# Near-window fetch from a smaller DRAM scratch with a clamped start, and a later unpack of the far half of the first window set, around the start of block 1

A Trainium2 kernel in Tile, reviewed for correctness before it was run.

## The reference

~~~python
import numpy as np
def setup_inputs():
    num_nodes, in_features, out_features = 4096, 64, 64
    num_edges = 50000
    n_heads = 4
    return {
        "x": np.random.randn(num_nodes, in_features).astype(np.float32),
        "edge_index": np.random.randint(0, num_nodes, (2, num_edges)).astype(np.int32),
        "weight": np.random.randn(n_heads, in_features, out_features).astype(np.float32) * 0.02,
        "att_src": np.random.randn(n_heads, out_features).astype(np.float32) * 0.02,
        "att_dst": np.random.randn(n_heads, out_features).astype(np.float32) * 0.02,
    }
def reference(x: np.ndarray, edge_index: np.ndarray, weight: np.ndarray,
              att_src: np.ndarray, att_dst: np.ndarray) -> np.ndarray:
    num_nodes, in_features = x.shape
    n_heads, _, out_features = weight.shape
    x_proj = np.zeros((n_heads, num_nodes, out_features), dtype=np.float32)
    for h in range(n_heads):
        x_proj[h] = x @ weight[h]
    src_nodes = edge_index[0]
    dst_nodes = edge_index[1]
    num_edges = len(src_nodes)
    edge_scores = np.zeros((n_heads, num_edges), dtype=np.float32)
    for h in range(n_heads):
        src_att = np.sum(x_proj[h, src_nodes] * att_src[h], axis=-1)
        dst_att = np.sum(x_proj[h, dst_nodes] * att_dst[h], axis=-1)
        edge_scores[h] = src_att + dst_att
    edge_scores = np.where(edge_scores > 0, edge_scores, 0.2 * edge_scores)
    output = np.zeros((n_heads, num_nodes, out_features), dtype=np.float32)
    for h in range(n_heads):
        for i in range(num_edges):
            dst = dst_nodes[i]
            src = src_nodes[i]
            output[h, dst] += np.exp(edge_scores[h, i]) * x_proj[h, src]
    for h in range(n_heads):
        for dst in range(num_nodes):
            edges_to_dst = np.where(dst_nodes == dst)[0]
            if len(edges_to_dst) > 0:
                total = np.sum(np.exp(edge_scores[h, edges_to_dst]))
                output[h, dst] /= (total + 1e-8)
    return output.transpose(1, 0, 2).reshape(num_nodes, -1).astype(np.float32)
import numpy as _np_drawn
_drawn = setup_inputs
def setup_inputs():
    _np_drawn.random.seed(189195722)
    return _drawn()
~~~

## The kernel before

This version passed the check below.

~~~python
import dataclasses
from contextlib import ExitStack
import numpy as np
import concourse.bass as bass
import concourse.tile as tile
from concourse import mybir
from concourse._compat import with_exitstack
from concourse.masks import make_identity
P = 128
ALPHA = 0.2
F32 = mybir.dt.float32
BF16 = mybir.dt.bfloat16
I32 = mybir.dt.int32
OP = mybir.AluOpType
ACTF = mybir.ActivationFunctionType
AX = mybir.AxisListType.X
PSUM = bass.MemoryType.PSUM
L = 512
RUN = 8
NR = P // RUN
RL = RUN * L
RUN1 = 4
NEAR = 64
SETS = RUN // RUN1 * 2
W1 = L // SETS
W2 = 128
BD = 128
FINE = 2
KPAD = float(1 << 24)
def av(a, off, *dims):
    return dataclasses.replace(a, offset=a.offset + off, ap=[list(a.ap[0])] + [list(d) for d in dims])
@with_exitstack
def kernel_body(ctx: ExitStack, tc: tile.TileContext, x: bass.AP, edge_index: bass.AP,
                         weight: bass.AP, att_src: bass.AP, att_dst: bass.AP, out: bass.AP):
    nc = tc.nc
    V, S, G, T = nc.vector, nc.scalar, nc.gpsimd, nc.tensor
    N, Din = x.shape
    H, _, Dout = weight.shape
    E = edge_index.shape[1]
    NB = N // P
    ND = -(-N // BD)
    NI = -(-ND // 8)
    SG = N // NR
    C = H * Dout
    CW = C + H
    XC = Din + 2 * H
    assert (N, Din, H, Dout) == (4096, 64, 4, 64)
    E0, rem = divmod(E, P)
    EL = E0 + (rem > 0)
    assert EL <= L
    t64 = edge_index.tensor
    ei = dataclasses.replace(t64, shape=[t64.shape[0], t64.shape[1], 2], dtype=I32).ap()
    skey1 = nc.dram_tensor("gat_sorted1", (1, P * L + W1), F32).ap()
    skey2 = nc.dram_tensor("gat_sorted2", (1, P * L + W2), I32).ap()
    near2 = nc.dram_tensor("gat_near2", (1, (NR - 1) * L + RL + W2), I32).ap()
    bin_dram = nc.dram_tensor("gat_bins", (8 * NI, NR, 2, W2), BF16).ap()
    cst = ctx.enter_context(tc.tile_pool(name="cst", bufs=1))
    order = ExitStack()
    order.enter_context(tc.manual_schedule())
    eS = cst.tile([P, EL, 2], I32)
    eD = cst.tile([P, EL, 2], I32)
    EH = EL // 2
    for e in (slice(0, EH), slice(EH, E0)):
        for t, k, eng in ((eS, 0, nc.sync), (eD, 1, nc.scalar)):
            eng.dma_start(out=t[:, e, :], in_=ei[k, 0:P * E0, :].rearrange("(p e) c -> p e c", p=P)[:, e, :])
    if rem:
        r0 = rem // 32 * 32
        V.memset(eS[r0:P, E0, :], N)
        V.memset(eD[r0:P, E0, :], 0)
        for t, k, eng in ((eS, 0, nc.sync), (eD, 1, nc.scalar)):
            eng.dma_start(out=t[0:rem, E0, :], in_=ei[k, P * E0:E, :])
    pidx = cst.tile([P, 1], I32)
    G.iota(pidx[:], pattern=[[1, 1]], base=0, channel_multiplier=1)
    io = cst.tile([P, P], I32)
    G.iota(io[:], pattern=[[1, P]], base=0, channel_multiplier=0)
    ident = cst.tile([P, P], F32)
    make_identity(nc, ident[:])
    def bits(name, shift, mask):
        i = cst.tile([P, 1], I32, name=f"{name}_i")
        f = cst.tile([P, 1], F32, name=f"{name}_f")
        V.tensor_scalar(out=i[:], in0=pidx[:], scalar1=shift, scalar2=mask, op0=OP.logical_shift_right,
                        op1=OP.bitwise_and)
        G.tensor_copy(out=f[:], in_=i[:])
        return f
    sj = []
    for j in range(3):
        f = bits(f"b{j}", j, 1)
        G.tensor_scalar(out=f[:], in0=f[:], scalar1=-2.0, scalar2=1.0, op0=OP.mult, op1=OP.add)
        sj.append(f)
    sig4 = cst.tile([P, 1], F32)
    G.tensor_tensor(out=sig4[:], in0=sj[0][:], in1=sj[1][:], op=OP.mult)
    sig8 = cst.tile([P, 1], F32)
    G.tensor_tensor(out=sig8[:], in0=sig4[:], in1=sj[2][:], op=OP.mult)
    ioF = cst.tile([P, P], F32)
    V.tensor_copy(out=ioF[:], in_=io[:])
    nb1 = cst.tile([P, NR + 1], F32)
    V.tensor_scalar(out=nb1[:], in0=ioF[:, 0:NR + 1], scalar1=-float(SG), scalar2=0.5, op0=OP.mult, op1=OP.add)
    p8 = bits("p8", 3, 15)
    p4 = bits("p4", 2, 31)
    p16 = bits("p16", 4, 7)
    pm16 = bits("pm16", 0, 15)
    pm8 = bits("pm8", 0, 7)
    eps = cst.tile([P, 1], F32)
    G.memset(eps[:], 1e-8)
    ones = cst.tile([P, 1], F32)
    G.memset(ones[:], 1.0)
    goff = cst.tile([P, 1], F32)
    G.tensor_scalar(out=goff[:], in0=p8[:], scalar1=-float(SG * N), scalar2=None, op0=OP.mult)
    nb2 = cst.tile([P, ND + 1], F32)
    G.tensor_scalar(out=nb2[:], in0=ioF[:, 0:ND + 1], scalar1=-float(BD * SG), scalar2=-float(N * SG), op0=OP.mult,
                    op1=OP.max)
    G.tensor_scalar(out=nb2[:], in0=nb2[:], scalar1=0.5, scalar2=None, op0=OP.add)
    pF = cst.tile([P, 2], F32)
    G.tensor_copy(out=pF[:, 0:1], in_=pidx[:])
    G.tensor_scalar(out=pF[:, 1:2], in0=pF[:, 0:1], scalar1=float(P), scalar2=None, op0=OP.add)
    off1 = cst.tile([P, SETS], F32)
    for i in range(SETS):
        G.tensor_scalar(out=off1[:, i:i + 1], in0=pm8[:], scalar1=float(RUN1 * L), scalar2=float(8 * i * RUN1 * L),
                        op0=OP.mult, op1=OP.add)
    off2 = cst.tile([P, 1], F32)
    G.tensor_scalar(out=off2[:], in0=pm16[:], scalar1=float(RL), scalar2=None, op0=OP.mult)
    near = cst.tile([NEAR, 1], F32)
    G.tensor_scalar(out=near[:], in0=pm16[0:NEAR], scalar1=float(L - RL), scalar2=None, op0=OP.mult)
    boff = cst.tile([P, NI], F32)
    pg = cst.tile([P, 1], F32)
    G.tensor_scalar(out=pg[:], in0=pm16[:], scalar1=-float(N), scalar2=None, op0=OP.mult)
    for i in range(NI):
        G.tensor_scalar(out=boff[:, i:i + 1], in0=p16[:], scalar1=-float(BD), scalar2=-float(8 * i * BD),
                        op0=OP.mult, op1=OP.add)
        G.tensor_tensor(out=boff[:, i:i + 1], in0=boff[:, i:i + 1], in1=pg[:], op=OP.add)
    m16 = cst.tile([P, 16], F32)
    G.tensor_scalar(out=m16[:], in0=ioF[:, 0:16], scalar1=p8[:, 0:1], scalar2=None, op0=OP.is_equal)
    m8 = cst.tile([P, 8], F32)
    G.tensor_scalar(out=m8[:], in0=ioF[:, 0:8], scalar1=p16[:, 0:1], scalar2=None, op0=OP.is_equal)
    sel1 = cst.tile([P, SETS, P], F32)
    for i in range(SETS):
        G.tensor_scalar(out=sel1[:, i, :], in0=av(ioF[:], 8 * i, [0, 16], [1, 8]), scalar1=p4[:, 0:1], scalar2=None,
                        op0=OP.is_equal)
    sel2 = cst.tile([P, P], F32)
    G.tensor_scalar(out=sel2[:], in0=av(ioF[:], 0, [0, 8], [1, 16]), scalar1=p8[:, 0:1], scalar2=None,
                    op0=OP.is_equal)
    pad = cst.tile([1, W1], F32)
    G.memset(pad[:], KPAD)
    nc.gpsimd.dma_start(out=skey1[0:1, P * L:P * L + W1], in_=pad[:])
    padi = cst.tile([1, W2], I32)
    G.tensor_copy(out=padi[:], in_=pad[:, 0:W2])
    nc.gpsimd.dma_start(out=skey2[0:1, P * L:P * L + W2], in_=padi[:])
    identb = cst.tile([P, P], BF16)
    xa = cst.tile([P, NB, XC], BF16)
    AB = P + 2 * H
    adb = cst.tile([P, ND, AB], BF16)
    Wbd = cst.tile([P, 2, P], F32)
    wi1 = cst.tile([P, SETS], I32)
    ws1 = cst.tile([P, SETS], F32)
    we1 = cst.tile([P, SETS], F32)
    ws2 = cst.tile([P, NI], F32)
    we2 = cst.tile([P, NI], F32)
    over = cst.tile([1, 1], I32)
    long = cst.tile([P, 1], F32)
    most = cst.tile([1, 2], I32)
    class Sorter:
        def __init__(self, pool):
            self.a = [None, pool.tile([P, L], F32, name="sA"), pool.tile([P, L], F32, name="sB")]
            self.y = pool.tile([P, L], F32, name="sY")
            self.z = pool.tile([P, L], F32, name="sZ")
        def begin(self, first):
            self.a[0] = first
            self.cur = 0
        def step(self):
            s = self.a[self.cur]
            self.cur = 2 if self.cur == 1 else 1
            return s, self.a[self.cur]
        def flip(self, k, width=L, at=0):
            s, d = self.step()
            h = 1 << (k - 1)
            n = width >> k
            V.tensor_tensor(out=av(d[:], at, [2 * h, n], [1, h]), in0=av(s[:], at, [2 * h, n], [1, h]),
                            in1=av(s[:], at + 2 * h - 1, [2 * h, n], [-1, h]), op=OP.min)
            V.tensor_tensor(out=av(d[:], at + h, [2 * h, n], [1, h]), in0=av(s[:], at + h, [2 * h, n], [1, h]),
                            in1=av(s[:], at + h - 1, [2 * h, n], [-1, h]), op=OP.max)
        def half(self, j, width=L, to=None, at=0):
            s, d = self.step()
            d = to or d
            h = 1 << j
            n = width >> (j + 1)
            for o, op in ((0, OP.min), (h, OP.max)):
                V.tensor_tensor(out=av(d[:], at + o, [2 * h, n], [1, h]), in0=av(s[:], at, [2 * h, n], [1, h]),
                                in1=av(s[:], at + h, [2 * h, n], [1, h]), op=op)
        def pairs(self, alone):
            k = 8
            was = self.cur
            for at in (0, L // 2):
                self.cur = was
                self.flip(k, L // 2, at)
                for j in range(k - 2, k - 1 - alone, -1):
                    self.half(j, L // 2, at=at)
            for j in range(k - 1 - alone, -1, -1):
                self.half(j)
        def opposed(self, j):
            s, d = self.step()
            h = 1 << j
            n = L >> (j + 1)
            for o, op in ((0, OP.min), (h, OP.max)):
                V.scalar_tensor_tensor(out=av(d[:], o, [2 * h, n], [1, h]), in0=av(s[:], h, [2 * h, n], [1, h]),
                                       scalar=-1.0, in1=av(s[:], 0, [2 * h, n], [1, h]), op0=OP.mult, op1=op)
        def rows(self, first, n=L):
            w8 = -(-n // 8) * 8
            w128 = n // 128 * 128 if n % 128 <= 8 else L
            for k in range(first, 10):
                w = w8 if k <= 3 else w128 if k <= 7 else L
                self.flip(k, w)
                for j in range(k - 2, -1, -1):
                    self.half(j, w if k <= 7 or j > 6 else w128 if j > 2 else w8)
                if k == 3:
                    kept = self.cur
                if k == 7 and first <= 3:
                    assert self.cur == kept
        def turn(self):
            s, d = self.step()
            V.transpose(out=d[:], in_=s[:])
        def runs(self, size, to=None, fine=0, between=()):
            sig, levels = (sig4, 2) if size == 4 else (sig8, 3)
            s, d = self.step()
            V.stream_shuffle(out=self.z[:], in_=s[:], mask=[p ^ 1 for p in range(32)])
            V.tensor_scalar(out=self.y[:], in0=s[:], scalar1=sig[:, 0:1], scalar2=None, op0=OP.mult)
            V.scalar_tensor_tensor(out=d[:], in0=av(self.z[:], L - 1, [-1, L]), scalar=sig[:, 0:1], in1=self.y[:],
                                   op0=OP.mult, op1=OP.min)
            s, d = self.step()
            V.tensor_scalar(out=d[:], in0=s[:], scalar1=sj[0][:, 0:1], scalar2=None, op0=OP.mult)
            for j in range(8, -1, -1):
                self.half(j)
            for m in range(1, levels):
                self.turn()
                self.opposed(m)
                for j in range(m - 1, -1, -1):
                    self.half(j)
                self.turn()
                end = m == levels - 1
                last = fine if end else 0
                todo = list(between if end else ())
                for j in range(8, last - 1, -1):
                    self.half(j, to=to if end and j == last else None)
                    if todo:
                        todo.pop(0)(self.a[self.cur])
                assert not todo
            return to or self.a[self.cur]
    def store(skey, t):
        nc.sync.dma_start(out=skey[0, 0:P * L].rearrange("(p e) -> p e", p=P), in_=t[:])
    def below(pool, v, n, nbnd, nt, room):
        sgn = pool.tile([P, room + 1], F32, name="sgn")
        G.memset(sgn[:, 0:1], float(n))
        junk = pool.tile([P, n], F32, name="junk")
        for b in range(1, nt + 1):
            S.activation(out=junk[:], in_=v, func=ACTF.Sign, bias=nbnd[:, b:b + 1], scale=1.0,
                         accum_out=sgn[:, b:b + 1])
        if room > nt:
            S.copy(out=sgn[:, nt + 1:room + 1], in_=av(sgn[:], nt, [0, room - nt]))
        return sgn
    def counts(pp, sgn, nt, sels):
        ps = pp.tile([P, len(sels), nt + 1], F32, name="cnt_ps")
        for i, sel in enumerate(sels):
            T.matmul(out=ps[:, i, :], lhsT=sel, rhs=sgn[:], start=(i == 0), stop=True, skip_group_check=True)
        return ps
    def bounds(pool, ps):
        cnt = pool.tile([P, SETS, NR + 1], F32, name="cnt")
        pick = [pool.tile([P, SETS, NR], F32, name=f"pick{o}") for o in range(2)]
        sum = [pool.tile([P, SETS], F32, name=f"sum{o}") for o in range(2)]
        sides = (ws1, we1)
        steps = [lambda: V.tensor_scalar(out=cnt[:], in0=ps[:], scalar1=-0.5, scalar2=RUN1 * EL / 2, op0=OP.mult,
                                         op1=OP.add)]
        for f in (lambda o: V.tensor_tensor(out=pick[o][:], in0=cnt[:, :, o:o + NR],
                                            in1=av(m16[:], 0, [0, SETS], [1, NR]), op=OP.mult),
                  lambda o: V.tensor_reduce(out=sum[o][:], in_=pick[o][:], axis=AX, op=OP.add),
                  lambda o: V.tensor_tensor(out=sides[o][:], in0=sum[o][:], in1=off1[:], op=OP.add)):
            steps += [lambda f=f, o=o: f(o) for o in range(2)]
        steps.append(lambda: V.tensor_copy(out=wi1[:], in_=ws1[:]))
        return [lambda keys, f=f: f() for f in steps]
    class Stretches:
        def __init__(self, pool, ps):
            self.ps = ps
            self.cnt = pool.tile([P, 8 * NI + 1], F32, name="cnt")
            self.pick = [pool.tile([P, NI, 8], F32, name=f"pick{o}") for o in range(2)]
            self.sum = [pool.tile([P, NI], F32, name=f"sum{o}") for o in range(2)]
            self.at = [pool.tile([P, NI], I32, name=f"at{o}") for o in range(2)]
            self.to = [pool.tile([P, NI], I32, name=f"to{o}") for o in range(2)]
        def count(self):
            V.tensor_scalar(out=self.cnt[:], in0=self.ps[:, 0, :], scalar1=-0.5, scalar2=RUN * L / 2, op0=OP.mult,
                            op1=OP.add)
        def steps(self, o):
            up = o * ((1 << FINE) - 1)
            return (lambda: V.tensor_tensor(out=self.pick[o][:], in0=av(self.cnt[:], o, [8, NI], [1, 8]),
                                            in1=av(m8[:], 0, [0, NI], [1, 8]), op=OP.mult),
                    lambda: V.tensor_reduce(out=self.sum[o][:], in_=self.pick[o][:], axis=AX, op=OP.add),
                    lambda: V.tensor_scalar(out=self.at[o][:], in0=self.sum[o][:], scalar1=off2[:, 0:1],
                                            scalar2=float(up), op0=OP.add, op1=OP.add),
                    lambda: V.tensor_scalar(out=self.to[o][:], in0=self.at[o][:], scalar1=FINE, scalar2=FINE,
                                            op0=OP.logical_shift_right, op1=OP.logical_shift_left))
        def rest(self):
            return list(self.steps(1)) + [lambda t=t, i=i: V.tensor_copy(out=t[:], in_=i[:])
                                          for t, i in ((ws2, self.to[0]), (we2, self.to[1]))]
    def longest(pool, pp, k):
        ws, we = ((ws1, we1), (ws2, we2))[k]
        ps = pp.tile([1, P], F32, name=f"mx_ps{k}")
        mx = pool.tile([P, ws.shape[1]], F32, name=f"mx{k}")
        V.tensor_tensor(out=mx[:], in0=we[:], in1=ws[:], op=OP.subtract)
        mx1 = pool.tile([P, 1], F32, name=f"mxr{k}")
        V.tensor_reduce(out=mx1[:], in_=mx[:], axis=AX, op=OP.max)
        T.transpose(out=ps[:], in_=mx1[:], identity=ident[:])
        V.tensor_reduce(out=most[:, k:k + 1], in_=ps[:], axis=AX, op=OP.max)
    def excess(pool):
        d = pool.tile([P, SETS + NI], F32, name="over_d")
        mx = pool.tile([P, 1], F32, name="over_m")
        assert W1 == W2
        return [lambda: V.tensor_tensor(out=d[:, 0:SETS], in0=we1[:], in1=ws1[:], op=OP.subtract),
                lambda: V.tensor_tensor(out=d[:, SETS:SETS + NI], in0=we2[:], in1=ws2[:], op=OP.subtract),
                lambda: V.tensor_reduce(out=mx[:], in_=d[:], axis=AX, op=OP.max),
                lambda: V.tensor_scalar(out=long[:], in0=mx[:], scalar1=float(W1), scalar2=None, op0=OP.is_gt)]
    def room(k, n):
        return nc.values_load(most[0:1, k:k + 1], min_val=0, max_val=RUN * n,
                              skip_runtime_bounds_check_because="a count of a run's edges")
    def fetch(pool, skey, start, n, to, what):
        w = start.shape[1]
        if start.dtype == I32:
            wi = start
        else:
            wi = pool.tile([P, w], I32, name=f"wi{what}")[:]
            V.tensor_copy(out=wi, in_=start)
        for i in range(w):
            G.indirect_dma_start(out=to[:, i * n:(i + 1) * n], out_offset=None, in_=skey[:, :],
                                 in_offset=bass.IndirectOffsetOnAxis(ap=wi[:, i:i + 1], axis=1))
    def group(pool, pp, start, between=(), busy=None):
        fetch(pool, skey1, start, W1, raw, 1)
        kr = pool.tile([P, L], F32, name="kr")
        S.activation(out=kr[:], in_=raw[:], func=ACTF.Identity, bias=goff[:, 0:1])
        sgn = below(pool, kr[:], L, nb2, ND, 8 * NI)
        so.begin(raw)
        so.pairs(5)
        so.rows(9)
        st = Stretches(pool, counts(pp, sgn, 8 * NI, [sel2[:]]))
        if between:
            busy(32)
        ki = pool.tile([P, L], I32, name="ki")
        quiet = lambda keys: None
        so.runs(RUN, ki, FINE, [lambda keys: st.count(), *(between or (quiet, quiet)),
                                *(lambda keys, f=f: f() for f in st.steps(0))])
        if between:
            nc.sync.dma_start(out=near2[0, 0:NR * L].rearrange("(g e) -> g e", g=NR),
                              in_=ki[:].rearrange("(g r) e -> g r e", g=NR)[:, 0])
        store(skey2, ki)
        return st
    def tables(pr, pps, pp1):
        S.copy(out=identb[:], in_=ident[:])
        xf = pr.tile([P, NB, Din], F32)
        nc.scalar.dma_start(out=xf[:], in_=x.rearrange("(b p) d -> p b d", p=P))
        wS = pr.tile([Din, H, Dout], F32)
        nc.scalar.dma_start(out=wS[:], in_=weight.rearrange("h c o -> c h o"))
        attbd = pr.tile([P, 2, 4], F32)
        G.memset(attbd[:], 0.0)
        for h in range(H):
            for k, a in enumerate((att_src, att_dst)):
                nc.gpsimd.dma_start(out=attbd[(h % 2) * 64:(h % 2) * 64 + 64, h // 2, 2 * k + h % 2:2 * k + h % 2 + 1],
                                    in_=a[h:h + 1, :].rearrange("a o -> o a"))
        G.memset(Wbd[:], 0.0)
        for h in range(H):
            hh = h % 2
            nc.gpsimd.dma_start(out=Wbd[hh * 64:hh * 64 + 64, h // 2, hh * 64:hh * 64 + 64], in_=weight[h, :, :])
        uv = pr.tile([Din, 2, H], F32)
        for i in range(2):
            ps = pps.tile([P, Din], F32, tag="pp")
            T.transpose(out=ps[:], in_=wS[:, 2 * i:2 * i + 2, :], identity=ident[0:Din, 0:Din])
            wT = pr.tile([P, Din], F32, name=f"wT{i}")
            S.copy(out=wT[:], in_=ps[:])
            ps2 = pps.tile([Din, 4], F32, tag="pp")
            T.matmul(out=ps2[:], lhsT=wT[:], rhs=attbd[:, i, :], start=True, stop=True)
            S.copy(out=uv[:, :, 2 * i:2 * i + 2], in_=av(ps2[:], 0, [2, 2], [1, 2]))
        S.copy(out=xa[:, :, 2 * H:XC], in_=xf[:])
        xT = pr.tile([Din, N], F32)
        place = lambda n: 2 * n % N + 2 * n // N
        for q in range(NB // 4):
            ps = pps.tile([Din, 4, P], F32, tag="pp")
            for i in range(4):
                T.transpose(out=ps[:, i, :], in_=xf[:, 4 * q + i, :], identity=ident[:])
            S.copy(out=av(xT[:], place(4 * q * P), [2, 4 * P]), in_=av(ps[:], 0, [1, 4 * P]))
        for k, (n, nodes, to) in enumerate(((NB, lambda b: av(xT[:], place(b * P), [2, P]), xa[:, :, 0:2 * H]),
                                            (ND, lambda b: xT[:, b * BD:(b + 1) * BD], adb[:, :, P:AB]))):
            ps = pp1.tile([P, n, H], F32, name=f"at_ps{k}")
            for b in range(n):
                T.matmul(out=ps[:, b, :], lhsT=nodes(b), rhs=uv[:, k, :], start=(b == 0), stop=True,
                         skip_group_check=True)
            S.copy(out=to[:, :, 0:H], in_=ps[:])
            S.mul(out=to[:, :, H:2 * H], in_=ps[:], mul=ALPHA)
        S.copy(out=adb[:, :, 0:P], in_=av(identb[:], 0, [0, ND], [1, P]))
    NT = NR
    AW = 2 * BD + H
    CH = ((0, 6), (6, 6), (12, 4))
    S0 = P + 2 * H
    XW = 208
    PW = 256
    class Windows:
        def __init__(self, pool, start, close=False):
            self.win = pool.tile([P, NI, W2], I32, name="win")
            self.close = self.win
            if close:
                self.close = pool.tile([NEAR, 1, W2], I32, name="close")
                at = pool.tile([NEAR, 1], I32, name="close_at")
                G.tensor_scalar(out=at[:], in0=start[0:NEAR, 0:1], scalar1=near[:, 0:1], scalar2=None, op0=OP.add)
                fetch(pool, near2, at[:], W2, self.close[:, 0], 2)
            self.t = pool.tile([P, NI, 2, W2], I32, name="t")
            self.tb = pool.tile([P, NI, 2, W2], BF16, name="tb")
            fetch(pool, skey2, start, W2, self.win[:].rearrange("p i e -> p (i e)"), 2)
        def unpack(self, i, p0=0, p1=P):
            t, tb = self.t[p0:p1, i], self.tb[p0:p1, i]
            win = (self.close if p1 == NEAR else self.win)[p0:p1, i]
            V.tensor_scalar(out=t[:, 1, :], in0=win, scalar1=SG - 1, scalar2=None, op0=OP.bitwise_and)
            V.tensor_scalar(out=t[:, 0, :], in0=win, scalar1=8, scalar2=None, op0=OP.logical_shift_right)
            e = G if i or p0 else V
            e.tensor_copy(out=tb[:, 1, :], in_=t[:, 1, :])
            e.tensor_scalar(out=tb[:, 0, :], in0=t[:, 0, :], scalar1=boff[p0:p1, i:i + 1], scalar2=None, op0=OP.add)
            nc.sync.dma_start(out=bin_dram[8 * i + p0 // NR:8 * i + p1 // NR].rearrange("b g k e -> (b g) k e"), in_=tb)
    class Blocks:
        def __init__(self, ctx, sink):
            pool = lambda **kw: ctx.enter_context(tc.tile_pool(**kw))
            self.bcp = pool(name="bc", bufs=4)
            self.bp = pool(name="blk", bufs=2)
            self.wp = pool(name="wvs", bufs=1)
            self.psx = pool(name="ps_x", bufs=2, space=PSUM)
            self.psa = pool(name="ps_a", bufs=1, space=PSUM)
            self.sink = sink
            self.bc, self.oh, self.ex, self.xs, self.wv, self.val = ({} for _ in range(6))
        def load(self, b, parts=((0, NT),)):
            if b < ND:
                t = self.bcp.tile([P, 2 * NT * W2], BF16, name="bc")
                for t0, n in parts:
                    nc.sync.dma_start(out=t[:, t0 * PW:(t0 + n) * PW],
                                      in_=dataclasses.replace(bin_dram[b], offset=bin_dram[b].offset + t0 * PW,
                                                              ap=[[0, P], [1, n * PW]]))
                self.bc[b] = t
        def spread(self, b, c, tb, row, copy):
            if c == 0:
                self.bc[b] = self.bcp.tile([P, 2 * NT * W2], BF16, name="bc")
            t0, n = CH[c]
            ps = self.psx.tile([P, CH[0][1], PW], F32, name="ps")
            for i in range(n):
                T.matmul(out=ps[:, i, :], lhsT=av(identb[:], row(t0 + i), [0, P]), rhs=tb, start=(i % 2 == 0),
                         stop=True, skip_group_check=True)
            copy(out=self.bc[b][:, t0 * PW:(t0 + n) * PW], in_=av(ps[:], 0, [1, n * PW]))
        def onehot(self, b, t0=0, nt=NT, halves=(0, 1)):
            if b >= ND:
                return
            if t0 == 0 and halves[0] == 0:
                self.oh[b] = self.bp.tile([P, 3 * NT * W2], BF16, name="oh")
            oh, bc = self.oh[b], self.bc[b]
            for i in halves:
                if i == 0:
                    e = slice(2 * t0 * W2, 2 * (t0 + nt) * W2)
                    V.tensor_scalar(out=oh[:, e], in0=bc[:, e], scalar1=pF[:, 0:1], scalar2=None, op0=OP.is_equal)
                else:
                    V.tensor_scalar(out=av(oh[:], (2 * NT + t0) * W2, [W2, nt], [1, W2]),
                                    in0=av(bc[:], (2 * t0 + 1) * W2, [2 * W2, nt], [1, W2]),
                                    scalar1=pF[:, 1:2], scalar2=None, op0=OP.is_equal)
        def gather(self, b, c):
            if b >= ND:
                return
            oh = self.oh[b]
            if c == 0:
                self.ex[b] = self.bp.tile([P, 2, H, NT, 2], BF16, name="ex")
                self.xs[b] = self.bp.tile([P, NT, XW], BF16, name="xs")
            ex, xs = self.ex[b], self.xs[b]
            t0, n = CH[c]
            ps = self.psx.tile([P, CH[0][1], PW], F32, name="ps")
            hot = lambda k: oh[:, k * W2:(k + 1) * W2]
            for i in range(n):
                t = t0 + i
                T.matmul(out=ps[:, i, P:P + XC], lhsT=hot(2 * t + 1), rhs=xa[:, 2 * t, :], start=(i % 2 == 0),
                         stop=False, skip_group_check=True)
                T.matmul(out=ps[:, i, 0:S0], lhsT=hot(2 * t), rhs=adb[:, b, :], start=False, stop=False,
                         skip_group_check=True)
            for i in range(n):
                t = t0 + i
                T.matmul(out=ps[:, i, P:P + XC], lhsT=hot(2 * NT + t), rhs=xa[:, 2 * t + 1, :], start=False, stop=True,
                         skip_group_check=True)
            S.activation(out=av(ex[:], 2 * t0, [2, n], [2 * NT, 2 * H], [1, 2]),
                         in_=av(ps[:], P, [PW, n], [1, 2 * H], [0, 2]), func=ACTF.Exp)
            S.copy(out=xs[:, t0:t0 + n, 0:P + XC], in_=ps[:, 0:n, 0:P + XC])
            if c == len(CH) - 1:
                self.oh.pop(b), self.bc.pop(b)
        def weights(self, b):
            if b >= ND:
                return
            ex = self.ex.pop(b)
            wv = self.bp.tile([P, H, NT, 2], BF16, name="wv")
            V.tensor_tensor(out=wv[:], in0=ex[:, 0], in1=ex[:, 1], op=OP.max)
            self.wv[b] = [(wv, 0, NT)]
        def values(self, b, parts=1):
            xs, (wv, _, _) = self.xs[b], self.wv[b][0]
            val = self.bp.tile([P, NT, C], BF16, name="val")
            for h, nh, t, n in ((0, 2, 0, NT), (2, 1, 0, 12), (3, 1, 0, 12), (2, 1, 12, 4),
                                (3, 1, 12, 4)) if parts > 1 else ((0, H, 0, NT),):
                V.tensor_tensor(out=av(val[:], h * Dout + t * C, [Dout, nh], [C, n], [1, Din]),
                                in0=av(xs[:], S0 + t * XW, [0, nh], [XW, n], [1, Din]),
                                in1=av(wv[:], h * 2 * NT + 2 * t, [2, nh * n], [0, Din // 2], [1, 2]), op=OP.mult)
            self.val[b] = val
        def product(self, b, c):
            t0, n = CH[c]
            xs, ex = self.xs[b], self.ex[b]
            if c == 0:
                self.wv[b] = []
                self.val[b] = self.bp.tile([P, NT, C], BF16, name="val")
            wv = self.wp.tile([P, H, n, 2], BF16, name=f"wv{c}")
            V.tensor_tensor(out=wv[:], in0=ex[:, 0, :, t0:t0 + n], in1=ex[:, 1, :, t0:t0 + n], op=OP.max)
            self.wv[b].append((wv, t0, n))
            V.tensor_tensor(out=av(self.val[b][:], t0 * C, [Dout, H], [C, n], [1, Din]),
                            in0=av(xs[:], S0 + t0 * XW, [0, H], [XW, n], [1, Din]),
                            in1=av(wv[:], 0, [2, H * n], [0, Din // 2], [1, 2]), op=OP.mult)
            if c == len(CH) - 1:
                self.ex.pop(b)
        def sums(self, b, k, told=False):
            xs = self.xs[b]
            apart = b == ND - 1 and self.sink.apart
            if k < 0:
                self.acc = self.psa.tile([P, AW + 1], F32, name="acc")
                self.to = [self.acc[:, i * BD:(i + 1) * BD] for i in range(2)]
                if apart:
                    self.to = [self.psx.tile([P, CH[0][1], PW], F32, name="ps")[:, 0, 0:BD] for i in range(2)]
                for wv, t0, n in self.wv.pop(b):
                    for t in range(t0, t0 + n):
                        T.matmul(out=self.acc[:, 2 * BD:AW], lhsT=xs[:, t, 0:P],
                                 rhs=av(wv[:], 2 * (t - t0), [2 * n, H]), start=(t == 0), stop=(t == NT - 1),
                                 skip_group_check=True)
                if told:
                    T.matmul(out=self.acc[0:1, AW:AW + 1], lhsT=long[:], rhs=ones[:], start=False, stop=True,
                             skip_group_check=True)
                    V.tensor_scalar(out=over[:], in0=self.acc[0:1, AW:AW + 1], scalar1=0.5, scalar2=None, op0=OP.is_gt)
                if apart:
                    self.sink.take(b, self.acc[:, 2 * BD:AW], 2 * BD)
                return
            val = self.val[b]
            for t in range(NT):
                T.matmul(out=self.to[k], lhsT=val[:, t, k * P:(k + 1) * P], rhs=xs[:, t, 0:BD],
                         start=apart and t == 0, stop=(t == NT - 1), skip_group_check=True)
            if apart:
                self.sink.take(b, self.to[k], k * BD)
            elif k == 1:
                self.sink.take(b, self.acc[:, 0:AW])
            if k == 1:
                self.val.pop(b), self.xs.pop(b)
        def start(self):
            for c in range(len(CH)):
                self.gather(0, c)
            self.onehot(1)
            self.weights(0)
        def run(self, first=0, also={}, told=False):
            for b in range(first, ND):
                self.load(b + 4)
                if b not in self.val:
                    self.values(b, 2 if b == ND - 1 else 1)
                self.gather(b + 1, 0)
                if b:
                    self.sink.project(b - 1)
                self.sums(b, -1, told and b == 4)
                self.gather(b + 1, 1)
                self.gather(b + 1, 2)
                if b:
                    self.sink.invert(b - 1)
                self.onehot(b + 2, halves=(0,))
                self.weights(b + 1)
                self.onehot(b + 2, halves=(1,))
                if b:
                    self.sink.give(b - 1)
                self.sums(b, 0)
                self.sums(b, 1)
                if b in also:
                    also[b]()
            self.sink.project(ND - 1)
            self.sink.invert(ND - 1)
            self.sink.give(ND - 1, 2)
    class Finish:
        def __init__(self, ctx):
            self.apart = True
            self.aT, self.den = {}, {}
            self.fp = ctx.enter_context(tc.tile_pool(name="fin", bufs=2))
            self.psf = ctx.enter_context(tc.tile_pool(name="ps_f", bufs=1, space=PSUM))
        def take(self, b, acc, at=0):
            n = acc.shape[-1]
            if n in (AW, H):
                self.den[b] = self.fp.tile([P, AW], F32, name="aT")
            t = self.den[b]
            if n == AW:
                S.copy(out=t[:, 0:2 * BD], in_=acc[:, 0:2 * BD])
                self.aT[b] = [t[:, k * BD:k * BD + P] for k in range(2)]
            elif n != H:
                part = self.fp.tile([P, n], F32, name=f"part{at}")
                S.copy(out=part[:], in_=acc)
                self.aT.setdefault(b, []).append(part[:])
            if n in (AW, H):
                S.activation(out=t[:, 2 * BD:AW], in_=acc[:, n - H:n], func=ACTF.Identity, bias=eps[:, 0:1])
        def project(self, b):
            self.pf = self.psf.tile([P, C], F32, name="pf")
            for k, t in enumerate(self.aT.pop(b)):
                T.matmul(out=self.pf[0:t.shape[-1], k * P:(k + 1) * P], lhsT=t, rhs=Wbd[:, k, :],
                         start=(k == 0), stop=True, skip_group_check=True)
        def invert(self, b):
            self.inv = self.fp.tile([P, H], F32, name="inv")
            V.reciprocal(out=self.inv[:], in_=self.den.pop(b)[:, 2 * BD:AW])
        def give(self, b, parts=1):
            res = self.fp.tile([P, H, Dout], F32, name="res")
            nh = H // parts
            for k, eng in zip(range(parts), (nc.sync, nc.scalar)):
                h = slice(k * nh, (k + 1) * nh)
                V.tensor_tensor(out=res[:, h], in0=av(self.pf[:], k * nh * Dout, [Dout, nh], [1, Dout]),
                                in1=av(self.inv[:], k * nh, [1, nh], [0, Dout]), op=OP.mult)
                eng.dma_start(out=out.rearrange("(c b a) e -> b a c e", c=2, b=ND)[b, :, :, k * nh * Dout:(k + 1) * nh * Dout],
                              in_=res[:, h].rearrange("p h o -> p (h o)"))
    class Total:
        def __init__(self, total):
            self.apart = False
            self.total = total
        def take(self, b, acc):
            V.tensor_tensor(out=self.total[:, b, :], in0=acc, in1=self.total[:, b, :], op=OP.add)
        def project(self, b):
            pass
        def invert(self, b):
            pass
        def give(self, b, parts=1):
            pass
    def advance(pool, ws, we, w, what):
        n = ws.shape[1]
        at = pool.tile([P, n], F32, name=f"at{what}")
        gone = pool.tile([P, n], F32, name=f"gone{what}")
        V.tensor_tensor(out=gone[:], in0=ws[:], in1=we[:], op=OP.is_ge)
        V.tensor_scalar(out=at[:], in0=ws[:], scalar1=-1.0, scalar2=float(P * L), op0=OP.mult, op1=OP.add)
        V.tensor_tensor(out=at[:], in0=at[:], in1=gone[:], op=OP.mult)
        V.tensor_tensor(out=at[:], in0=at[:], in1=ws[:], op=OP.add)
        V.tensor_scalar(out=ws[:], in0=ws[:], scalar1=float(w), scalar2=None, op0=OP.add)
        return at
    key = cst.tile([P, L], F32)
    raw = cst.tile([P, L], F32)
    so = Sorter(cst)
    first = ExitStack()
    so1 = first.enter_context(tc.tile_pool(name="sort1", bufs=1))
    pr = first.enter_context(tc.tile_pool(name="pre", bufs=1))
    with tc.tile_pool(name="pps", bufs=2, space=PSUM) as pps, tc.tile_pool(name="pp1", bufs=1, space=PSUM) as pp1:
        sli = so1.tile([P, EL], I32)
        uF = so1.tile([P, EL], F32)
        dF = so1.tile([P, EL], F32)
        kF = so1.tile([P, EL], F32)
        so.begin(key)
        for t in (key, so.a[2]):
            V.memset(t[:, EL:L], KPAD)
        sgn = below(so1, av(eS[:], 0, [2, EL]), EL, nb1, NR, NR)
        for e, n in ((0, EH), (EH, EL - EH)):
            src = av(eS[:], 2 * e, [2, n])
            dst = av(eD[:], 2 * e, [2, n])
            c = slice(e, e + n)
            V.tensor_scalar(out=sli[:, c], in0=src, scalar1=2 * N - SG, scalar2=None, op0=OP.bitwise_and)
            V.tensor_scalar(out=dF[:, c], in0=dst, scalar1=float(N // 2), scalar2=-float((N - 1) * SG), op0=OP.is_ge,
                            op1=OP.mult)
            V.scalar_tensor_tensor(out=uF[:, c], in0=sli[:, c], scalar=float(N - 1), in1=src, op0=OP.mult, op1=OP.add)
            V.scalar_tensor_tensor(out=kF[:, c], in0=dst, scalar=float(2 * SG), in1=dF[:, c], op0=OP.mult, op1=OP.add)
            V.tensor_tensor(out=key[:, c], in0=uF[:, c], in1=kF[:, c], op=OP.add)
        cps = counts(pp1, sgn, NR, [sel1[:, i, :] for i in range(SETS)])
        tables(pr, pps, pp1)
        so.rows(1, EL)
        store(skey1, so.runs(RUN1, between=bounds(so1, cps)))
    with first as st:
        so2 = st.enter_context(tc.tile_pool(name="sort2", bufs=1))
        blocks = Blocks(st, Finish(st))
        class Lent:
            def tile(self, shape, dt, name):
                return blocks.sink.psf.tile(shape, dt, name=name, tag="pf")
        def busy(n):
            t = blocks.psa.tile([P, L], F32, name="warm", tag="acc")
            for i in range(n):
                T.matmul(out=t[:], lhsT=identb[:], rhs=adb[:, 0:4, 0:P], start=True, stop=True)
        kb0 = so2.tile([P, W2], I32)
        t0 = so2.tile([P, 2, W2], I32)
        tb0 = so2.tile([P, 2, W2], BF16)
        def relative(keys):
            V.tensor_scalar(out=kb0[:], in0=keys[:, 0:W2], scalar1=goff[:, 0:1], scalar2=None, op0=OP.add)
        def split(keys):
            V.tensor_scalar(out=t0[:, 0, :], in0=kb0[:], scalar1=8, scalar2=None, op0=OP.logical_shift_right)
            V.tensor_scalar(out=t0[:, 1, :], in0=kb0[:], scalar1=SG - 1, scalar2=None, op0=OP.bitwise_and)
            S.copy(out=tb0[:], in_=t0[:])
            for c in range(len(CH)):
                blocks.spread(0, c, tb0[:], lambda t: RUN * t, S.copy)
        stretches = group(so2, Lent(), wi1[:], (relative, split), busy)
        win = Windows(cst, stretches.to[0][:], True)
        for c in range(len(CH)):
            blocks.onehot(0, *CH[c])
            blocks.gather(0, c)
        busy(7)
        checks = stretches.rest() + excess(so2)
        for f in checks[:4]:
            f()
        blocks.product(0, 0)
        for f in checks[4:]:
            f()
        win.unpack(0, 0, NEAR)
        for b in (2, 3):
            blocks.load(b, CH if b == 2 else ((0, NT),))
        for c in (1, 2):
            blocks.product(0, c)
        win.unpack(0, NEAR, P)
        blocks.load(4)
        for c in range(len(CH)):
            blocks.spread(1, c, win.tb[:, 0], lambda t: NT + t, S.copy)
            blocks.onehot(1, *CH[c])
        blocks.sums(0, -1)
        blocks.gather(1, 0)
        blocks.sums(0, 0)
        blocks.gather(1, 1)
        blocks.gather(1, 2)
        blocks.sums(0, 1)
        for c in range(len(CH)):
            blocks.onehot(2, *CH[c])
            blocks.product(1, c)
        blocks.run(1, {b: lambda i=i: win.unpack(i) for b, i in ((2, 1), (6, 2), (10, 3))}, True)
        again = nc.values_load(over[0:1, 0:1], min_val=0, max_val=1, skip_runtime_bounds_check_because="0 or 1")
    order.close()
    with tc.If(again > 0):
        with tc.tile_pool(name="all", bufs=1) as al:
            with tc.tile_pool(name="pp2", bufs=1, space=PSUM) as pp2:
                longest(al, pp2, 0)
            n1 = room(0, EL)
            total = al.tile([P, ND, AW], F32)
            V.memset(total[:], 0.0)
            with tc.For_i(0, n1, W1):
                at1 = advance(al, ws1, we1, W1, 1)
                with tc.tile_pool(name="sort3", bufs=1) as so3, tc.tile_pool(name="pp3", bufs=1, space=PSUM) as pp3:
                    for f in group(so3, pp3, at1[:]).rest():
                        f()
                    longest(so3, pp3, 1)
                m2 = room(1, L)
                with tc.For_i(0, m2, W2):
                    with ExitStack() as st:
                        win = Windows(st.enter_context(tc.tile_pool(name="win", bufs=1)), advance(al, ws2, we2, W2, 2)[:])
                        for i in range(NI):
                            win.unpack(i)
                        blocks = Blocks(st, Total(total))
                        for b in range(4):
                            blocks.load(b)
                        blocks.onehot(0)
                        blocks.start()
                        blocks.run()
            with ExitStack() as st:
                fin = Finish(st)
                for b in range(ND):
                    fin.take(b, total[:, b, :])
                    fin.project(b)
                    fin.invert(b)
                    fin.give(b)
_INS = ['x', 'edge_index', 'weight', 'att_src', 'att_dst']
_OUTS = [((4096, 256), 'float32')]
def kernel(**inputs):
    import numpy as _np
    import concourse.bacc as _bacc
    import concourse.tile as _tile
    from concourse import mybir as _mybir
    from concourse.bass_utils import run_bass_kernel_spmd as _run
    nc = _bacc.Bacc("TRN2", target_bir_lowering=False, num_devices=1)
    arrays, args = {}, []
    for name in _INS:
        a = _np.ascontiguousarray(inputs[name])
        if a.dtype.kind in "iu":
            a = a.astype(_np.int64)
        arrays[f"in_{name}_dram"] = a
        args.append(nc.dram_tensor(f"in_{name}_dram", a.shape, _mybir.dt.from_np(a.dtype), kind="ExternalInput").ap())
    for i, (shape, dtype) in enumerate(_OUTS):
        dt = _mybir.dt.from_np(_np.dtype(dtype))
        args.append(nc.dram_tensor(f"out_{i}_dram", shape, dt, kind="ExternalOutput").ap())
    with _tile.TileContext(nc) as tc:
        kernel_body(tc, *args)
    r = _run(nc, [arrays], core_ids=[0])
    got = tuple(r.results[0][f"out_{i}_dram"] for i in range(len(_OUTS)))
    return got[0]
~~~

## The change

The change shrinks the `gat_near2` scratch to the 16 rows of 512 keys that are really written, and clamps each near-window start so that a 128-key fetch stays inside its own row. It also moves `win.unpack(0, NEAR, P)` and `blocks.load(4)` behind the first chunk of block 1's spread and one-hot. Block 1 uses only window rows 16 to 31, so the vector engine can begin it sooner. The far-half conversion moves from GpSimd to the vector engine to shorten the chain towards block 4.

~~~diff
--- before.py
+++ after.py
@@ -51,9 +51,9 @@
     t64 = edge_index.tensor
     ei = dataclasses.replace(t64, shape=[t64.shape[0], t64.shape[1], 2], dtype=I32).ap()
     skey1 = nc.dram_tensor("gat_sorted1", (1, P * L + W1), F32).ap()
     skey2 = nc.dram_tensor("gat_sorted2", (1, P * L + W2), I32).ap()
-    near2 = nc.dram_tensor("gat_near2", (1, (NR - 1) * L + RL + W2), I32).ap()
+    near2 = nc.dram_tensor("gat_near2", (1, NR * L), I32).ap()
     bin_dram = nc.dram_tensor("gat_bins", (8 * NI, NR, 2, W2), BF16).ap()
     cst = ctx.enter_context(tc.tile_pool(name="cst", bufs=1))
     order = ExitStack()
     order.enter_context(tc.manual_schedule())
@@ -120,8 +120,11 @@
     off2 = cst.tile([P, 1], F32)
     G.tensor_scalar(out=off2[:], in0=pm16[:], scalar1=float(RL), scalar2=None, op0=OP.mult)
     near = cst.tile([NEAR, 1], F32)
     G.tensor_scalar(out=near[:], in0=pm16[0:NEAR], scalar1=float(L - RL), scalar2=None, op0=OP.mult)
+    most_near = cst.tile([NEAR, 1], F32)
+    G.tensor_scalar(out=most_near[:], in0=pm16[0:NEAR], scalar1=float(L), scalar2=float(L - W2), op0=OP.mult,
+                    op1=OP.add)
     boff = cst.tile([P, NI], F32)
     pg = cst.tile([P, 1], F32)
     G.tensor_scalar(out=pg[:], in0=pm16[:], scalar1=-float(N), scalar2=None, op0=OP.mult)
     for i in range(NI):
@@ -402,9 +405,10 @@
             self.close = self.win
             if close:
                 self.close = pool.tile([NEAR, 1, W2], I32, name="close")
                 at = pool.tile([NEAR, 1], I32, name="close_at")
-                G.tensor_scalar(out=at[:], in0=start[0:NEAR, 0:1], scalar1=near[:, 0:1], scalar2=None, op0=OP.add)
+                G.tensor_scalar(out=at[:], in0=start[0:NEAR, 0:1], scalar1=near[:, 0:1],
+                                scalar2=most_near[:, 0:1], op0=OP.add, op1=OP.min)
                 fetch(pool, near2, at[:], W2, self.close[:, 0], 2)
             self.t = pool.tile([P, NI, 2, W2], I32, name="t")
             self.tb = pool.tile([P, NI, 2, W2], BF16, name="tb")
             fetch(pool, skey2, start, W2, self.win[:].rearrange("p i e -> p (i e)"), 2)
@@ -412,9 +416,9 @@
             t, tb = self.t[p0:p1, i], self.tb[p0:p1, i]
             win = (self.close if p1 == NEAR else self.win)[p0:p1, i]
             V.tensor_scalar(out=t[:, 1, :], in0=win, scalar1=SG - 1, scalar2=None, op0=OP.bitwise_and)
             V.tensor_scalar(out=t[:, 0, :], in0=win, scalar1=8, scalar2=None, op0=OP.logical_shift_right)
-            e = G if i or p0 else V
+            e = G if i else V
             e.tensor_copy(out=tb[:, 1, :], in_=t[:, 1, :])
             e.tensor_scalar(out=tb[:, 0, :], in0=t[:, 0, :], scalar1=boff[p0:p1, i:i + 1], scalar2=None, op0=OP.add)
             nc.sync.dma_start(out=bin_dram[8 * i + p0 // NR:8 * i + p1 // NR].rearrange("b g k e -> (b g) k e"), in_=tb)
     class Blocks:
@@ -699,13 +703,14 @@
         for b in (2, 3):
             blocks.load(b, CH if b == 2 else ((0, NT),))
         for c in (1, 2):
             blocks.product(0, c)
-        win.unpack(0, NEAR, P)
-        blocks.load(4)
         for c in range(len(CH)):
             blocks.spread(1, c, win.tb[:, 0], lambda t: NT + t, S.copy)
             blocks.onehot(1, *CH[c])
+            if c == 0:
+                win.unpack(0, NEAR, P)
+                blocks.load(4)
         blocks.sums(0, -1)
         blocks.gather(1, 0)
         blocks.sums(0, 0)
         blocks.gather(1, 1)
~~~

## The check

The check is the build for the chip, then a run in the instruction-level simulator with its race detector on. The run must end, and the outputs must be finite and agree with the reference within bounds. The ways it can end:

A. it passes
B. a data race: two accesses to the same memory (SBUF, PSUM or DRAM) that nothing orders, a PSUM bank conflict among them
C. a semaphore race: a wait that different increments can meet, or an increment or clear that is not ordered with a wait and can change what the wait sees
D. deadlock or hang: instructions wait on each other for ever, whether the build finds the cycle, the simulator stops, or the run times out
E. NaN or inf turns up in an output or on the way
F. wrong values: finite, but they differ from the reference by more than the check allows
G. a read of memory that was never written or still holds another tile's data, or an access out of bounds
H. the build refuses the kernel: no space, an operand or instruction that the hardware rules do not allow, or a check of the builder such as low-precision accumulation
I. the chip stops the program with an error

## The review, before the run

**Near scratch bounds.** `near2` now has `NR * L` = 8192 elements, and the store of `ki[...][:, 0]` writes all of them. `near` turns a start of `g*4096 + s` into `g*512 + s`. `most_near` caps that at `g*512 + 384`. The largest fetch, at g = 15, covers 8064 to 8191, which is in bounds and written.

**Clamp and values.** The near half holds blocks 0 to 3. A source group has about 3125 edges, so block 3 starts near 293 with a deviation of about 17. The cap of 384 is more than five deviations away and should not bind. Both pointer scalars are F32 `[64, 1]` on the same partitions, which is legal.

**Engine choice in `unpack`.** `e = G if i else V` puts the far half on V. Inputs, outputs and `boff[p0:p1]` all start at partition 64, so the form is sound.

**`bin_dram` order.** `unpack(0, NEAR, P)` writes rows 4 to 7. `blocks.load(4)` still follows it, and later loads come after that. Loads 2 and 3 read rows 2 and 3, which the near half wrote. This is safe.

**Slots.** `bc` has four buffers. First writes now run 0, 2, 3, 1, 4, and block 4 takes the slot of block 0, whose last reader `onehot(0, ...)` is already issued. `oh` keeps its order. No slot cycle appears.

**Deadlock through the move.** V's far unpack must wait for the c = 0 spread matmuls that read `win.tb`. Those depend only on earlier work, and the chain continues through `S.copy` and `onehot(1, 0, 6)`. There is no cycle, and Tile orders the write after the read.

**Reads of `win.tb`: the least trusted place.** The moved code runs `blocks.spread(1, 0, win.tb[:, 0], lambda t: NT + t, S.copy)` before `win.unpack(0, NEAR, P)`. Inside it is:

`T.matmul(out=ps[:, i, :], lhsT=av(identb[:], row(t0 + i), [0, P]), rhs=tb, ...)`

The moving operand is `win.tb[:, 0]` on all 128 partitions. `av` keeps `a.ap[0]`, so the stationary operand also spans 128 partitions. The identity column picks row 16 + t by multiplying the other 127 rows by zero. It does not restrict what is read.

At that point only `win.unpack(0, 0, NEAR)` has written the tile, so partitions 64 to 127 of `tb[:, 0]` have no writer. The tile comes from `cst` with `bufs=1` and a name used once there, so no earlier data lies beneath it. `cst` also stays open from the start, so no closed pool has left bytes there.

The previous order unpacked both halves before any spread of block 1. The c = 0 chunk issues six such matmuls, for rows 16 to 21. Each reads 64 unwritten partitions, and 0 × NaN is NaN, so every element of those `ps` columns becomes NaN. Tile's dependency turns the later unpack into a write after this read, which makes the early read certain.

If nothing stopped there, `is_equal` on NaN would give zero. Block 1 would then silently lose its edges from source groups 0 to 5: finite but wrong sums. On hardware, stale bits that happened to be finite would multiply to zero and hide the fault. Slicing both operands to `[0:NEAR]` for this spread would remove the dependence.

The remaining doubt is which symptom is reported: the unwritten read, the NaN it yields, or the final mismatch. The read of unwritten bytes comes first.

A 0.03, B 0.01, C 0.01, D 0.01, E 0.36, F 0.07, G 0.49, H 0.01, I 0.01

Forecast: G

## The result

The version read memory that it had not written, or went out of bounds.

~~~text
RuntimeError: Attempt to read data for sbuf tensor tb_826 (id: 105) accessed memory that's partially uninitialized
~~~

## The repair

A later version passed the same check. Against the failing version:

~~~diff
--- before.py
+++ after.py
@@ -445,7 +445,7 @@
             t0, n = CH[c]
             ps = self.psx.tile([P, CH[0][1], PW], F32, name="ps")
             for i in range(n):
-                T.matmul(out=ps[:, i, :], lhsT=av(identb[:], row(t0 + i), [0, P]), rhs=tb, start=(i % 2 == 0),
+                T.matmul(out=ps[:, i, :], lhsT=av(identb[0:tb.shape[0]], row(t0 + i), [0, P]), rhs=tb, start=(i % 2 == 0),
                          stop=True, skip_group_check=True)
             copy(out=self.bc[b][:, t0 * PW:(t0 + n) * PW], in_=av(ps[:], 0, [1, n * PW]))
         def onehot(self, b, t0=0, nt=NT, halves=(0, 1)):
@@ -705,7 +705,7 @@
         for c in (1, 2):
             blocks.product(0, c)
         for c in range(len(CH)):
-            blocks.spread(1, c, win.tb[:, 0], lambda t: NT + t, S.copy)
+            blocks.spread(1, c, win.tb[0:NEAR, 0], lambda t: NT + t, S.copy)
             blocks.onehot(1, *CH[c])
             if c == 0:
                 win.unpack(0, NEAR, P)
~~~

## Which parts matter

Each of these was run through the same check:

- only the part of the repair at lines 448 to 448 (from `T.matmul(out=ps[:, i, :], lhsT=av(identb[:], row(t0 + i), [0, P]), rhs`) of the failing version: read memory that it had not written, or went out of bounds, as before
- only the part of the repair at lines 708 to 708 (from `blocks.spread(1, c, win.tb[:, 0], lambda t: NT + t, S.copy)`) of the failing version: was refused by the build ("AssertionError: matmul contraction dimension (K) mismatch: lhsT has 128, rhs has 64 /   line 777, in kernel: kernel_body(tc, *args) /   line 708, in kernel_body: blocks.spread(1, c, win.tb[0:NEAR, 0], lambda t: NT + t, S.copy)")

## Why

**The fault.** The change moved `win.unpack(0, NEAR, P)` below the first `blocks.spread(1, c, win.tb[:, 0], lambda t: NT + t, S.copy)`, under `if c == 0:`. When that first chunk runs, only `win.unpack(0, 0, NEAR)` has written the `tb` tile of `win`. Partitions 0 to 63 of `tb[:, 0]` hold data, and partitions 64 to 127 have no writer yet.

The spread needs few rows. With `CH[0]` equal to `(0, 6)` and `row = NT + t`, chunk 0 wants rows 16 to 21, which lie in the near half. The matmul reads more than it needs:

`T.matmul(out=ps[:, i, :], lhsT=av(identb[:], row(t0 + i), [0, P]), rhs=tb, ...)`

Here `rhs` is `win.tb[:, 0]`, which is 128 partitions by 256 columns. `av` keeps the partition dimension of `identb[:]`, so the contraction runs over all 128 partitions. One row is chosen by multiplying the other 127 by zero, and a multiplied row is still a read row. Half of the moving operand is unwritten, which fits `Attempt to read data for sbuf tensor tb_826 (id: 105) accessed memory that's partially uninitialized`.

In the version before the change, both `unpack` calls came before any spread of block 1. The same full-height read was then harmless.

**The repair.** Two lines work together, and the runs of parts show that each alone fails.

- Line 708 passes `win.tb[0:NEAR, 0]`, so the moving operand covers only written partitions. Alone, the build refuses it with `lhsT has 128, rhs has 64`, because the stationary operand is still full height.
- Line 448 cuts the identity to `identb[0:tb.shape[0]]`. Alone it changes nothing: `tb.shape[0]` is still 128, and the unwritten read remains.

Together they contract over 64 partitions. Every row that the block 1 spreads select, 16 to 31, lies inside them, so the product is the same as before. This is a cure, not a silencing, because the unwritten bytes are no longer operands. The block 0 spread passes `tb0[:]` with 128 partitions, so its identity slice is unchanged.

**Lines with no part in it.** The smaller `near2`, the `most_near` clamp, `e = G if i else V` and the moved `blocks.load(4)` all stay in the version that passes. The moved far-half unpack stays too; its new place is legal once the spread no longer reads that half. Moving the unpack back above the loop should also remove the read (not run with the rest of this change).

**Not settled.** The message names a tensor and no instruction. That the first chunk's matmul is the reader follows from the code order and from the repair, not from the message. What values would have come out if the simulator had gone on is not run.

## On a chip

It could do harm, though not always: a finite leftover in partitions 64 to 127 is multiplied by zero and vanishes, while a leftover that reads as a bf16 NaN or infinity would be expected to turn its column of the first chunk into NaN, so that block 1's edges there would be lost or weighted wrongly. This rests on the kernel's code, on the usual floating-point rule that zero times NaN or infinity is NaN, and on the `lhsT.T @ rhs` product given in the Trainium skill, "TensorE: Matmul & The Clock Gate"; no chip run is shown, and nothing shown says what unwritten SBUF holds.

## The review in hindsight

The review was right, in letter and in cause. The deciding step was to read the operands of the moved call by their partition extent rather than by the rows they select: "The identity column picks row 16 + t by multiplying the other 127 rows by zero. It does not restrict what is read." It then checked that no earlier data could lie under `tb`, since the tile comes from `cst` with `bufs=1`.

It weighed the read itself against the NaN that would follow and placed the read first, as the run confirmed, though with only 0.49 on G and 0.36 on E. Its suggested fix, slicing both operands to `[0:NEAR]`, matches the repair that passed, and the runs of parts bear out that both operands must be sliced. Its findings that the clamp, the engine choice and the `bc` slots were safe agree with the repaired version passing with those lines unchanged.

## What to carry to other kernels

When a producer that fills a tile in parts is moved past a consumer, compare the consumer's full access pattern with the parts already written, not with the rows whose values matter. A matmul that selects a row with an identity column reads every partition of its contraction, and the zero weights do not excuse unwritten ones. To narrow such a read, slice both operands to the same partitions, and check that every selected row lies inside the slice and is written: slicing the moving operand alone was refused for a contraction mismatch here.
